# A change to a kernel

A Trainium2 kernel in raw Bass. Each change is traced through the code before it is run; then its result is given, and at the end why.

## The inputs

From the reference program:

~~~python
D_MODEL = 1024
BATCH = 1
SEQ = 512
DEPTH = 2
GRID_W = 64
CTX_LEN = 256
HEAD_DIM = 64
N_MIXERS = 4
GROUP_HEADS = D_MODEL // (N_MIXERS * HEAD_DIM)
GROUP_WIDTH = GROUP_HEADS * HEAD_DIM
KV_HEADS = GROUP_HEADS // 2
KV_WIDTH = KV_HEADS * HEAD_DIM
Q_BLOCK = 128
WINDOW = 128
ROPE_THETA = 10000.0
GLA_DK = HEAD_DIM // 2
GLA_KW = GROUP_HEADS * GLA_DK
GLA_GATE_RANK = 16
GLA_GATE_TAU = 16.0
GLA_CHUNK = 64
MLSTM_CHUNK = 64
D_FF = 4 * D_MODEL
N_MOD = 6
EPS = 1e-6
NEG = -1e30
IN_SPLITS = (GROUP_WIDTH, KV_WIDTH, KV_WIDTH,
             GROUP_WIDTH, KV_WIDTH, KV_WIDTH,
             GLA_KW, GLA_KW, GROUP_WIDTH, GROUP_WIDTH, 2 * GLA_GATE_RANK,
             GROUP_WIDTH, GROUP_WIDTH, GROUP_WIDTH, GROUP_WIDTH,
             2 * GROUP_HEADS, 2 * GROUP_HEADS)
IN_WIDTH = sum(IN_SPLITS)
kernel_name = 'hybrid_parallel_heads_dit_block'
_drawn_inputs = setup_inputs
def setup_inputs(seed: int = 0) -> dict:
    key = jax.random.key(seed)
    ks = jax.random.split(key, 24)
    f32 = jnp.float32
    nrm = lambda k, shape, s: jax.random.normal(k, shape, f32) * s
    D = D_MODEL
    return {
        'x': nrm(ks[0], (BATCH, SEQ, D), 1.0),
        'c': nrm(ks[1], (BATCH, D), 1.0),
        'ctx': nrm(ks[2], (BATCH, CTX_LEN, D), 1.0),
        'c_ctx': nrm(ks[3], (D,), 1.0),
        'w_mod': nrm(ks[4], (DEPTH, D, N_MOD * D), 0.5 * D ** -0.5),
        'b_mod': nrm(ks[5], (DEPTH, N_MOD * D), 0.02),
        'g_norm1': 1.0 + nrm(ks[6], (DEPTH, D), 0.02),
        'g_norm2': 1.0 + nrm(ks[7], (DEPTH, D), 0.02),
        'w_in': nrm(ks[8], (DEPTH, D, IN_WIDTH), D ** -0.5),
        'g_q_a': 1.0 + nrm(ks[9], (DEPTH, HEAD_DIM), 0.02),
        'g_k_a': 1.0 + nrm(ks[10], (DEPTH, HEAD_DIM), 0.02),
        'g_q_b': 1.0 + nrm(ks[11], (DEPTH, HEAD_DIM), 0.02),
        'g_k_b': 1.0 + nrm(ks[12], (DEPTH, HEAD_DIM), 0.02),
        'sink_b': nrm(ks[13], (DEPTH, GROUP_HEADS), 0.5),
        'w_gla_gate': nrm(ks[14], (DEPTH, 2, GLA_GATE_RANK, GLA_KW), GLA_GATE_RANK ** -0.5),
        'b_gla_gate': nrm(ks[15], (DEPTH, 2, GLA_KW), 0.1),
        'g_gla_out': 1.0 + nrm(ks[16], (DEPTH, HEAD_DIM), 0.02),
        'b_mlstm_i': nrm(ks[17], (DEPTH, 2, GROUP_HEADS), 0.1),
        'b_mlstm_f': 3.0 + nrm(ks[18], (DEPTH, 2, GROUP_HEADS), 0.5),
        'g_mlstm_out': 1.0 + nrm(ks[19], (DEPTH, HEAD_DIM), 0.02),
        'w_out': nrm(ks[20], (DEPTH, D, D), D ** -0.5),
        'w_mlp1': nrm(ks[21], (DEPTH, D, D_FF), D ** -0.5),
        'w_mlp2': nrm(ks[22], (DEPTH, D_FF, D), D_FF ** -0.5),
    }
def setup_inputs(seed=0):
    import zlib
    import numpy as np
    out = dict(_drawn_inputs(seed))
    spreads = {}
    factors = {'g_norm1': 6.718,
     'g_norm2': 4.381,
     'g_q_a': 8.0,
     'g_k_a': 8.0,
     'g_q_b': 8.0,
     'g_k_b': 8.0,
     'sink_b': 8.0,
     'b_gla_gate': 8.0,
     'g_gla_out': 8.0,
     'b_mlstm_i': 64.0,
     'g_mlstm_out': 64.0}
    for name, (base, spread) in spreads.items():
        noise = np.random.default_rng([zlib.crc32(name.encode()), seed]).standard_normal(out[name].shape)
        drawn = base * np.exp(spread * noise) if base else spread * noise
        out[name] = __import__('jax').numpy.asarray(drawn.astype(out[name].dtype))
    for name, factor in factors.items():
        out[name] = (out[name] * factor).astype(out[name].dtype)
    return out
~~~

## The kernel

This version passes the check below. Parts that the changes do not touch are left out, as marked.

~~~python
import numpy as np
import concourse.bass as bass
from concourse import mybir
F32 = mybir.dt.float32
F32R = mybir.dt.float32r
BF16 = mybir.dt.bfloat16
U8 = mybir.dt.uint8
ALU = mybir.AluOpType
ACT = mybir.ActivationFunctionType
AX_X = mybir.AxisListType.X
P = 128
D_MODEL = 1024
SEQ = 512
CTX = 256
T = SEQ + CTX
DEPTH = 2
GRID_W = 64
HD = 64
KD = D_MODEL // P
TILES = T // P
LAT_TILES = SEQ // P
GLA_DK = 32
GATE_RANK = 16
GLA_TAU = 16.0
# ... lines 25 to 30 left out
IN_SLOTS = 12
# ... lines 32 to 38 left out
FEATS = 13
G_OF = (0, 0, 1, 2, 2, 3)
# ... lines 41 to 57 left out
PREP_AT = 41
# ... lines 59 to 63 left out
GROUPS = [(s, m) for s in range(IN_SLOTS) for m in range(2) if (s, m) != (1, 1)]
VC_SLOT, VD_SLOT, VAB_SLOT, R_SLOT = 2, 5, 9, 10
LEVELS_AT = 22
IN_BANK = (4, 5, 6, 7, 6)
GATE_U = 4
# ... lines 69 to 76 stand in the diff
C_GROUP = C_HM + 8
C_KEEP = C_GROUP + 2
# ... lines 79 to 83 left out
V_CC = KD
V_L = 2 * KD
# ... lines 86 to 92 stand in the diff
class Tally:
    def __init__(self):
        self.n = 0
        self.term = None
    def add(self, k=1):
        self.n += k
        return self.at(0)
# ... lines 100 to 110 left out
def build(nc, x_in, ctx_in, w_big, w_mod, vecs, consts, gla_gate, rows, out):
    def place(name, off, shape, dt=F32):
        return nc.alloc_sbuf_tensor_at(name, [P] + list(shape), dt, offset=off)
    base = (nc.sbuf_base + 63) // 64 * 64
    cur = [base]
    def keep(name, shape, dt=F32):
        size = int(np.prod(shape)) * {F32: 4, F32R: 4, BF16: 2, U8: 1}[dt]
        off = cur[0]
        cur[0] += (size + 31) // 32 * 32
        return place(name, off, shape, dt)
    RX = cur[0]
# ... lines 122 to 127 left out
    cst = keep("cst", [C_KEEP])
    ones = keep("ones", [1])
    lmask = keep("lmask", [8, P], U8)
    ident_b = keep("ident_b", [P], BF16)
# ... lines 132 to 141 left out
    mod_acc_at = cur[0]
    mod_part = keep("mod_part", [WC])
    csw = keep("csw", [KD, 32])
    wg = keep("wg", [2, P])
    rowc = keep("rowc", [4 + 2 * 256])
    nsink = keep("nsink", [4])
    eps = keep("eps", [1])
# ... lines 149 to 154 stand in the diff
    dex = keep("dex", [2, TILES])
    mp = keep("mp", [TILES])
    mend = keep("mend", [TILES])
    dec = keep("dec", [TILES])
    dcb = keep("dcb", [4, TILES])
# ... lines 160 to 166 stand in the diff
    hm8 = cst[:, C_HM:C_HM + 4]
    row2 = cst[:, C_HM + 4:C_HM + 6]
    row4 = cst[:, C_HM + 4:C_HM + 8]
    TB = T * 4
    RH = cur[0]
    RS = RH + KD * TB
# ... lines 173 to 176 left out
    h_hi = place("h_hi", RH, [KD, T], F32R)
    h_lo = place("h_lo", RS, [KD, T], F32R)
# ... lines 179 to 192 left out
    ft = [None] * FEATS
    v_ab = place("v_ab", RU + 6 * TB, [TILES, 256])
    for i in range(6):
        ft[i] = place(f"ft{i}", RU + i * TB, [T])
    for i in range(6, FEATS):
        ft[i] = place(f"ft{i}", RU + (i + 2) * TB, [T])
# ... lines 199 to 229 left out
    op_hi1 = [place(f"op_hi1{r}", a, [4, HALF1], F32R) for r, a in enumerate(op1_at)]
    op_lo1 = [place(f"op_lo1{r}", a + OPB1, [4, HALF1], F32R) for r, a in enumerate(op1_at)]
    op_t1 = [place(f"op_t1{r}", a + OPB1, [4, HALF1]) for r, a in enumerate(op1_at)]
    t2b1 = place("t2b1", RV, [4, HALF1])
# ... lines 234 to 245 stand in the diff
    rs = place("rs", SPARE + 2 * P * 4, [2, 4])
    pre = [place(f"pre{d}", RU + d * TB, [T]) for d in range(2)]
    ls = [place(f"ls{d}", RU + (2 + d) * TB, [T]) for d in range(2)]
    ex = place("ex", RU + 2 * TB, [2, T])
# ... lines 250 to 277 left out
    ps = nc.alloc_psum_tensor("ps", [P, 4096], F32)
# ... lines 279 to 285 left out
    def bank(b, a=0, n=512):
        return ps[:, b * 512 + a:b * 512 + a + n]
    def heads_of(nt):
        return ps[:, 2048:4096].rearrange("p (h c) -> p h c", h=4)[:, :, 0:nt * P]
    def pair(g, a=0, n=1024):
        return bank(2 * (g % 2), a, n)
    S = {}
    def sem(name):
        if name not in S:
            S[name] = nc.alloc_semaphore(name)
        return S[name]
    def tile_landed(name):
        return sem(f"tile_landed{('11', '12', '21', '22').index(name)}")
    def cols(j, n=1):
        return slice(j * P, (j + n) * P)
# ... lines 301 to 320 left out
    def slot_landed(j):
        return sem(f"slot_landed{j}")
# ... lines 323 to 331 left out
    def lvec(l, i, n=1):
        b = (V_L if l == 0 else LV1_AT) + i
        return vcol[l][:, b:b + n]
    def att_pairs(l):
        js = (range(TILES), (0, 4, 1, 5, 2, 3)) if l == 0 else (range(LAT_TILES), range(LAT_TILES))
        return [(m, j, p) for m in range(2) for j in js[m] for p in range(2)]
    def pairs_to(l):
        return sum(len(att_pairs(i)) for i in range(l + 1))
    def key_span(m, j):
        if j >= LAT_TILES:
            return 512, [4, 5], []
        if m == 0:
            return 0, [0, 1, 2, 3, 4, 5], []
        k0, k1 = max(0, j - 1), min(LAT_TILES - 1, j + 1)
        n = k1 - k0 + 1
        lo = 512 - n * P
        masks = []
        if j > 0:
            masks.append((m_left, lo))
        if j < LAT_TILES - 1:
            masks.append((m_right, 512 - P))
        return lo, list(range(k0, k1 + 1)) + [4, 5], masks
# ... lines 354 to 363 left out
    def qk_of(d):
        return ps[:, 2 * 512:4 * 512].rearrange("p (f a b t) -> p a b f t", f=2, a=2, b=2)[:, d]
    def joins(l, s):
# ... lines 367 to 372 stand in the diff
    N_W = MLP_1
    def landed(w):
        if w == PROJ + 2:
            return slot_landed(7), 32
# ... lines 377 to 410 left out
    def n_q(l):
        return T if l < DEPTH - 1 else SEQ
    def token_tiles(l, s, m):
        if l == DEPTH - 1 and s >= R_SLOT:
            return 2 * m, 2
# ... lines 416 to 421 stand in the diff
        if GROUPS[g] in FEAT_OF:
            return sem("ft_ready"), FEATS * l + n_ft
        return sem("vt_ready"), 10 * l + len(done) - n_ft
# ... lines 425 to 431 left out
        at = level_half(bb[d], l, li, d)[:, :, h - 1 if d == 0 else 0]
        return bc(at, h)
    blk = nc.Block()
    with blk:
        @blk.sync
        def _(sp):
            sp.dma_start(vin[0:V_ALL, :], vecs[0:V_ALL, :]).then_inc(sem("c_landed"), 16)
            sp.dma_start(vin1[0:LV1, :], vecs[V_ALL:V_ALL + LV1, :]).then_inc(sem("c_landed"), 16)
            sp.dma_start(cst[:], consts[:, 0:C_KEEP]).then_inc(sem("c_landed"), 16)
# ... lines 441 to 445 left out
            def load_mod(idx, to=raw[1]):
                if mods.term is not None or mods.n > 0:
                    sp.wait_ge(sem("mod_summed"), mods.at(0))
                sp.dma_start(to[:], idx).then_inc(sem("mod_landed"), 16)
                mods.add()
            def load_w(idx, w):
# ... lines 452 to 459 left out
                sp.dma_start(raw_of(w)[:], idx).then_inc(landed(w)[0], 16)
# ... lines 461 to 480 left out
            for i in range(FIRST_MODS // 2):
                for j in (i, FIRST_MODS // 2 + i):
                    sp.dma_start(first_mod[j][:], mslot(j)).then_inc(slot_landed(j), 16)
# ... lines 484 to 492 left out
            for l in range(DEPTH):
                sp.dma_start(rowc[:], rows[l:l + 1, :].to_broadcast([P, rows.shape[1]])).then_inc(sem("lay_landed"), 16)
                sp.dma_start(wg[:], gla_gate[l]).then_inc(sem("lay_landed"), 16)
                w0, d0 = l * PROJ, l * LAYER_SLOTS
                for s in range(IN_SLOTS):
# ... lines 498 to 507 left out
                    if s < KEEP_PARTS:
                        ks = slice(s * KD // KEEP_PARTS, (s + 1) * KD // KEEP_PARTS)
                        sp.dma_start(x_keep.rearrange("p (k t) -> p k t", k=KD)[:, ks, :],
                                     xT[:, ks, :]).then_inc(sem("x_kept"), 16)
                if l == 0:
                    load_mod(mslot(out_mod(l, 0)))
                sp.wait_ge(sem("qk_ready"), 6 * (l + 1))
                sp.wait_ge(sem("x_kept"), 16 * KEEP_PARTS * (l + 1))
                sp.dma_start(xT[:], x_keep.rearrange("p (k t) -> p k t", k=KD)).then_inc(sem("x_back"), 16)
                load_w(wslot(d0 + IN_SLOTS + 2), w0 + IN_SLOTS + 2)
                if l == 0:
                    load_mod(mslot(out_mod(l, 1)))
                load_w(wslot(d0 + IN_SLOTS + 3), w0 + IN_SLOTS + 3)
                if l == DEPTH - 1:
# ... lines 522 to 525 left out
                    def op_store1(P_):
                        sp.wait_ge(sem("op_lo"), OP1 + 4 + P_)
                        for x, t in enumerate((op_hi1, op_lo1)):
                            sp.dma_start(op_cache1[P_, x].rearrange("p (k t) -> p k t", k=4),
                                         t[P_ % 3][:].bitcast(F32)).then_inc(slot_landed(P_ % 3), 16)
                    def op_load1(P_, q, q_before, P_before):
                        sp.wait_ge(sem("big_done"), big1(q_before, P_before, 1))
                        for x, t in enumerate((op_hi1, op_lo1)):
                            sp.dma_start(t[P_ % 3][:].bitcast(F32),
                                         op_cache1[P_, x].rearrange("p (k t) -> p k t", k=4)).then_inc(slot_landed(P_ % 3), 16)
# ... lines 536 to 704 left out
            def T_(name):
                return c.setdefault(name, Tally())
# ... lines 707 to 739 left out
                gp.wait_ge(sem("yc_ready"), TILES * l + nj)
# ... lines 741 to 773 left out
                gp.wait_ge(sem("scb_done"), pairs_to(l))
# ... lines 775 to 792 left out
        def _(act):
# ... lines 794 to 796 left out
            def T_(name):
                return c.setdefault(name, Tally())
# ... lines 799 to 813 left out
            def step(ins):
                ins.then_inc(sem("act_step"), 1)
                act.wait_ge(sem("act_step"), own.add())
# ... lines 817 to 931 left out
            def gla_step(l, q):
# ... lines 933 to 943 left out
                    act.wait_ge(sem("x_kept"), 16 * KEEP_PARTS * (l + 1))
# ... lines 945 to 975 left out
                elif q == 18:
                    act.wait_ge(sem("r_raw"), l + 1)
                    nc.scalar.activation(r1[64:128, :], r1[64:128, :], ACT.Exp).then_inc(sem("r_ready"), 1)
                    nc.scalar.activation(r2[:], r2[:], ACT.Exp).then_inc(sem("r_ready"), 1)
                    nc.scalar.activation(dec[:], dec[:], ACT.Exp).then_inc(sem("r_ready"), 1)
                elif q == 14:
                    act.wait_ge(sem("ex_raw"), l + 1)
                    nc.scalar.activation(ex[:], ex[:], ACT.Exp, scale=1.0 / GLA_TAU).then_inc(sem("ex_ready"), 1)
                    nc.scalar.activation(dex[:], dex[:], ACT.Exp, scale=1.0 / GLA_TAU).then_inc(sem("ex_ready"), 1)
# ... lines 985 to 1000 left out
                elif x == 12:
                    for d in range(2):
                        nc.scalar.activation(bb[d][:, 0:n], bb[d][:, 0:n], ACT.Exp,
                                             scale=1.0 / GLA_TAU).then_inc(sem("bexp_ready"), 1)
                elif LEVELS_AT + 16 <= q < LEVELS_AT + 16 + n // P // 2:
                    for j in (2 * (q - LEVELS_AT - 16), 2 * (q - LEVELS_AT - 16) + 1):
                        act.wait_ge(sem("oc_done"), TILES * l + j + 1)
                        nc.scalar.activation(y_c[:, j, :], bank(4 + j % 4, 0, 256), ACT.Copy).then_inc(sem("yc_ready"), 1)
                if q in (44, 45):
                    c_ = q - 44
                    j0, nt = halves(l)[c_]
                    act.wait_ge(sem("vt_ready"), 10 * l + 8)
# ... lines 1013 to 1022 left out
            def squares(l, i):
                n = prep_n(l, i)
                if i == 0:
                    act.wait_ge(sem("oc_done"), TILES * l + n_q(l) // P)
# ... lines 1027 to 1032 stand in the diff
                act.wait_ge(sem("msab_ready"), 6 * l + i + 1)
                nc.scalar.activation(rab[i % 3][:, 0:n], bank(4, 0, n), ACT.Ln, bias=eps[:, 0:1],
                                     scale=1.0 / HD).then_inc(sem("lnab_done"), 1)
                act.wait_ge(sem("lnab_done"), 6 * l + i + 1)
                nc.scalar.activation(rab[i % 3][:, 0:n], rab[i % 3][:, 0:n], ACT.Exp,
                                     scale=-0.5).then_inc(sem("rab_ready"), 1)
# ... lines 1039 to 1042 left out
            def mod_out(i):
                act.wait_ge(sem("mod_used"), FIRST_MODS + 1 + i)
                for m in range(2):
                    at = 2 * (FIRST_MODS + i) + m
# ... lines 1047 to 1052 stand in the diff
                for s in range(IN_SLOTS):
                    for m in range(2):
                        q = 4 * s + 2 * m
                        if pending is not None and (s, m) in GROUPS:
# ... lines 1057 to 1064 left out
                        if (s, m) in FEAT_OF:
# ... lines 1066 to 1068 left out
                            if f == 12:
                                ins = nc.scalar.activation(ft[f][:], pair(g, 0, T), ACT.Identity,
                                                           bias=lvec(l, LV_GB), scale=1.0)
                            else:
# ... lines 1073 to 1078 stand in the diff
            def attention(l):
                pairs = att_pairs(l)
                n = len(pairs)
# ... lines 1082 to 1095 stand in the diff
                    if n_lat == 0:
                        return
                    if u == 0:
                        act.wait_ge(sem("qk_ready"), 6 * (l + 1))
# ... lines 1100 to 1104 left out
                    act.wait_ge(sem("trb_done"), T_("trb").add())
                    nc.scalar.activation(probT[u % 2][:, 8:8 + n_lat, :], bank(6, 0, n_lat * P).rearrange(
                        "p (k t) -> p k t", t=P), ACT.Copy).then_inc(sem("eb_ready"), 1)
# ... lines 1108 to 1115 stand in the diff
                    if u >= 1:
                        evac(u - 1)
                    if GATE_U <= u < GATE_U + 3:
                        half = ro[:, 0:n_q(l) // P, 256:512]
                        if u == GATE_U:
                            act.wait_ge(sem("vt_ready"), 10 * (l + 1))
# ... lines 1122 to 1128 left out
                    if u == GATE_U + 2:
                        act.wait_ge(sem("msc_ready"), l + 1)
                        rsqrt_mean(ms_c[:, 0:n_q(l) // P * 4]).then_inc(sem("rstdc_ready"), 1)
                evac(n - 1)
                T_("nba").add(n), T_("nbb").add(n), T_("trc").add(n), T_("pv").add(n)
            def mlstm(l):
# ... lines 1135 to 1139 left out
                def decays(s):
                    for d in range(2):
# ... lines 1142 to 1145 left out
                        for h in range(4):
                            ins = nc.scalar.activation(wb[s % 2][:, d, h, :], bank(d, h * P, P), ACT.Exp,
                                                       bias=col[:, j, 0, d, h:h + 1], scale=-1.0)
                        ins.then_inc(sem("w_ready"), 1)
                def weigh_inter(s):
                    for d in range(2):
# ... lines 1152 to 1155 left out
                        for h in range(4):
                            ins = nc.scalar.activation(t1[:, d, h, :], bank(6 + h % 2, (2 * d + h // 2) * 65, 65), ACT.Copy,
                                                       scale=col[:, j, 1, d, h:h + 1])
# ... lines 1159 to 1395 left out
        def _(dve):
            c = {}
            def T_(name):
                return c.setdefault(name, Tally())
            big = Tally()
            own = Tally()
            def step(ins):
                ins.then_inc(sem("dve_step"), 1)
                dve.wait_ge(sem("dve_step"), own.add())
# ... lines 1405 to 1483 left out
            def norm(l, which, n_t):
# ... lines 1485 to 1534 left out
                low(KD - 1)
# ... lines 1536 to 1541 stand in the diff
                    for m in range(2):
                        q = 4 * s + 2 * m
                        if pending is not None and (s, m) in GROUPS:
# ... lines 1545 to 1548 left out
                            mod_copy(bank(7, 256 * (1 - m), WC), 2 - m)
                        elif in_mod(l, s, m) is not None:
# ... lines 1551 to 1556 stand in the diff
                                tokens(l, s, m)
                        row_at(l, q)
                        gla_step(l, q + 1)
                        row_at(l, q + 1)
                v.memset(vd1[:, :, :, 64:65], 1.0).then_inc(sem("vd_ones"), 1)
            def tokens(l, s, m):
# ... lines 1563 to 1569 stand in the diff
                elif s == VC_SLOT:
                    dst = vc[:, j0:j0 + n, :]
                elif s == VD_SLOT:
                    dst = vd1[:, j0:j0 + n, :, 0:64]
# ... lines 1574 to 1576 left out
                v.tensor_copy(dst, src).then_inc(sem("vt_ready"), 1)
            def gla_step(l, q):
# ... lines 1579 to 1602 left out
                    dve.wait_ge(sem("x_kept"), 16 * KEEP_PARTS * (l + 1))
# ... lines 1604 to 1623 left out
                elif 0 <= x < 16:
# ... lines 1625 to 1631 left out
                    if x == 3:
                        dve.wait_ge(sem("snap_ready"), 5 * (l + 1))
                        st = snap[:].rearrange("p d j (h c) -> p (d j) h c", c=64)
                        mask = hm8[:, 0:4].unsqueeze(1).unsqueeze(3).to_broadcast([P, 2 * TILES, 4, 64])
                        v.tensor_tensor(st, st, mask, ALU.mult).then_inc(sem("snap_masked"), 1)
# ... lines 1637 to 1643 left out
                if q in (44, 46):
                    c_ = (q - 44) // 2
                    j0, nt = halves(l)[c_]
# ... lines 1647 to 1649 left out
                i = q - PREP_AT
                if i == -1:
# ... lines 1652 to 1660 stand in the diff
                nj = n_q(l) // P
                half = ro[:, 0:nj, which * 256:(which + 1) * 256]
                gain = rowc[:, 4 + 256 * which:260 + 256 * which].unsqueeze(1).to_broadcast([P, nj, 256])
# ... lines 1664 to 1682 left out
            def decayed_q(l, li):
# ... lines 1684 to 1686 left out
                v.tensor_tensor(eq, ft[6][:, 0:n], eq, ALU.mult).then_inc(sem("lev_q"), 1)
            def merge(l, li, hf):
                j0, nt = halves(l)[hf]
# ... lines 1690 to 1718 left out
                    dve.wait_ge(sem("ft_ready"), FEATS * l + 3)
# ... lines 1720 to 1768 left out
                    dve.wait_ge(sem("rows_split"), l + 1)
# ... lines 1770 to 1776 stand in the diff
                    dve.wait_ge(sem("oc_done"), TILES * l + n_q(l) // P)
                if i >= 3:
# ... lines 1779 to 1787 stand in the diff
                dve.wait_ge(sem("turned"), 6 * l + i + 1)
                dve.wait_ge(sem("rab_ready"), 6 * l + i + 1)
                ins = v.tensor_tensor(ft[i][:, lat], rt[i % 3][:], rab[i % 3][:, lat], ALU.mult)
# ... lines 1791 to 1793 left out
                ins.then_inc(sem("qk_ready"), 1)
            def attention(l):
                pairs = att_pairs(l)
# ... lines 1797 to 1820 stand in the diff
                    if u >= 2:
# ... lines 1822 to 1825 left out
                def sums(jj):
                    m, _, _ = pairs[2 * jj]
                    jp = jj % 2
                    dve.wait_ge(sem("exp_done"), e0 + 4 * jj + 4)
# ... lines 1830 to 1832 left out
                    v.reciprocal(rs[:, jp], psum_e[:, jp, :]).then_inc(sem("rs_ready"), 1)
                def tile_out(jj):
                    m, j, _ = pairs[2 * jj]
                    dve.wait_ge(sem("bc_done"), T_("bc").add())
                    step(v.tensor_copy(bcr[:], bank(7, 256, 256).rearrange("p (a t) -> p a t", a=2)))
# ... lines 1838 to 1846 stand in the diff
                        sums(u // 2 - 1)
# ... lines 1848 to 1852 left out
                    if u == GATE_U:
                        nj = n_q(l) // P
                        dve.wait_ge(sem("sqc_ready"), 2 * l + 1)
                        v.tensor_reduce(ms_c[:, 0:nj * 4], sq_c[:, 0:nj, :].rearrange("p j (h c) -> p (j h) c", c=64),
                                        AX_X, ALU.add).then_inc(sem("msc_ready"), 1)
# ... lines 1858 to 2316 left out
                dve.wait_ge(sem("x_back"), 16 * (l + 1))
# ... lines 2318 to 2399 left out
        def _(pe):
            c = {}
            def T_(name):
                return c.setdefault(name, Tally())
# ... lines 2404 to 2519 left out
            def gla_step(l, q):
                if q in (8, 9):
                    d = q - 8
                    if d == 0:
                        pe.wait_ge(sem("ft_ready"), FEATS * l + 3)
# ... lines 2525 to 2540 left out
                elif q in (18, 19):
                    if q == 18:
                        pe.wait_ge(sem("ktc_ready"), 2 * (l + 1))
                        pe.wait_ge(sem("vt_ready"), 10 * l + 2)
# ... lines 2545 to 2554 left out
                    level(l, q - LEVELS_AT)
                elif 16 <= q - LEVELS_AT < 16 + n_q(l) // P // 2:
# ... lines 2557 to 2563 stand in the diff
                    j = ORDER[d][s]
                    ins = mm(bank(IN_BANK[s], d * 256, 256), ktc[d][:, cols(j)], vc[:, j, :], start=True, stop=True)
                ins.then_inc(sem("u_done"), 1)
            def level(l, x):
                li, hf = x // 2, x % 2
                j0, nt = halves(l)[hf]
# ... lines 2570 to 2586 left out
            def gla_out(l, j):
# ... lines 2588 to 2591 left out
                elif j >= 4:
                    pe.wait_ge(sem("yc_ready"), TILES * l + j - 3)
# ... lines 2594 to 2600 left out
            def mean_squares(l, i):
# ... lines 2602 to 2605 left out
                ins = mm(bank(4), block, r[:, 0:SEQ], start=True, stop=True)
# ... lines 2607 to 2620 stand in the diff
                for s in range(IN_SLOTS):
                    r = wts.n % 2
                    for m in range(2):
# ... lines 2624 to 2634 left out
                        if s > 0 and g >= 2:
                            pe.wait_ge(*evacuated(l, g - 2))
                        if (s, m) == (0, 0):
                            feature_pair(0, r, (h_hi, h_lo), (n_q(l), T), (sem("h_ready"), h0),
# ... lines 2639 to 2644 left out
                        else:
                            j0, n = token_tiles(l, s, m)
# ... lines 2647 to 2657 stand in the diff
            def attention(l):
                pairs = att_pairs(l)
# ... lines 2660 to 2710 stand in the diff
                    m, j, p = pairs[u]
                    _, keys, _ = key_span(m, j)
                    n_lat = len(keys) - 2
# ... lines 2714 to 2726 left out
                    if p == 1:
                        jp = u // 2 % 2
# ... lines 2729 to 2736 left out
                def keys_out():
                    for a, w in ((0, 4), (4, 2)):
                        for j in range(a, a + w):
                            for p_ in range(2):
# ... lines 2741 to 2750 stand in the diff
                    if u >= 1:
# ... lines 2752 to 2755 left out
            def mlstm(l):
                def rows_out(s):
                    for d in range(2):
                        j = ORDER[d][s]
                        mk = (p_after, p_before)[d]
# ... lines 2761 to 3086 left out
    at, c = {}, 0
    for n, w in names:
        at[n] = np.arange(c, c + w)
# ... lines 3090 to 3102 left out
def _out_rows():
    pairs = [np.arange(256 * m + 64 * h, 256 * m + 64 * h + 64) for m in range(2) for h in (0, 2, 1, 3)]
    return np.concatenate(pairs + [np.arange(512, D_MODEL)])
def _constants():
    c = np.zeros((P, C_ALL), np.float32)
# ... lines 3108 to 3118 stand in the diff
    row = (t // GRID_W).astype(np.float32)
    col = (t % GRID_W).astype(np.float32)
# ... lines 3121 to 3127 stand in the diff
            c[32 * h:32 * h + 32, C_HM + h] = 1.0
    for i in range(4):
# ... lines 3130 to 3140 left out
def kernel(**inputs):
# ... lines 3142 to 3145 left out
    slots, mods, vrows, gate, row_list = [], [], [a["c"][0].reshape(KD, P), a["c_ctx"].reshape(KD, P)], [], []
    for l in range(DEPTH):
# ... lines 3148 to 3159 left out
        if l > 0:
            vrows.append(a["b_mod"][l - 1].reshape(48, P)[48 - KD:])
# ... lines 3162 to 3167 stand in the diff
        gate.append(g)
        row_list.append(np.concatenate([a["sink_b"][l], np.tile(a["g_gla_out"][l], 4), np.tile(a["g_mlstm_out"][l], 4)]))
# ... lines 3170 to 3179 left out
~~~

## The check

Each version is built for the chip and then run in the instruction-level simulator with its race detector on. The run must end, and the outputs must be finite and agree with the reference within bounds. A version can fail by a data race, a semaphore race, a deadlock, NaN or inf, wrong values, a read of memory that it has not written, or a refusal by the build. The simulator fills memory that was never written with NaN and refuses most reads of bytes that still belong to an earlier tile.

## Change 1, to the kernel above

~~~diff
--- before.py
+++ after.py
@@ -69,8 +69,8 @@
 Q_FEATS = (0, 1, 3, 4, 6, 8, 9)
 ORDER = ((4, 5, 0, 1, 2, 3), (5, 4, 3, 2, 1, 0))
 LEVELS = (64, 32, 16, 8, 4, 2, 1)
-C_IDENT, C_BLOCK, C_SWAP = 0, P, 2 * P
-C_COS = 3 * P
+C_IDENT, C_BLOCK = 0, P
+C_COS = 2 * P
 C_SIN = C_COS + SEQ
 C_SEL = C_SIN + SEQ
 C_HM = C_SEL + 8
@@ -86,7 +86,8 @@
 LV_BMOD, LV_G1, LV_G2, LV_GB = 0, 48, 56, 64
 LV_GQK = 65
 LV_BG = 69
-LV = 71
+LV_GSW = 71
+LV = 75
 V_ALL = V_L + LV
 LV1_AT = KD
 LV1 = LV1_AT + LV
@@ -149,6 +150,7 @@
     mx = keep("mx", [2, 2])
     nb = keep("nb", [2, 2])
     gqk = keep("gqk", [4])
+    gqk_swap = keep("gqk_swap", [4])
     se = keep("se", [2, 4])
     es = keep("es", [2, 4])
     psum_e = keep("psum_e", [2, 4])
@@ -160,7 +162,6 @@
     col = keep("col", [TILES, 2, 4, 4])
     ident = cst[:, C_IDENT:C_IDENT + P]
     block = cst[:, C_BLOCK:C_BLOCK + P]
-    swap = cst[:, C_SWAP:C_SWAP + P]
     cos = cst[:, C_COS:C_COS + SEQ]
     sin = cst[:, C_SIN:C_SIN + SEQ]
     sel = cst[:, C_SEL:C_SEL + 8]
@@ -234,12 +235,12 @@
     s2_buf = place("s2_buf", RU + 2 * HB1 + KD * WC * 4, [KD, WC])
     mlp_raw1 = {"11": raw[1], "12": raw[0], "21": raw21, "22": raw22}
     h_mlps, op_his, op_los = (h_mlp, h_mlp1), (op_hi, op_hi1), (op_lo, op_lo1)
-    gswap = place("gswap", mod_acc_at, [P])
     ms_c = place("ms_c", mod_acc_at + 512, [TILES * 4])
     ms_d = place("ms_d", mod_acc_at + 640, [TILES * 4])
     rab = [place(f"rab{i}", RX + i * TB, [T]) for i in range(3)]
     rt = [place(f"rt{i}", RX + 3 * TB + i * 2048, [SEQ]) for i in range(3)]
-    st = [place(f"st{i}", RX + 5 * TB + i * 2048, [SEQ]) for i in range(2)]
+    st = [place(f"st{i}", RX + 5 * TB + i * 2048, [SEQ]) for i in range(3)]
+    prob_first = place("prob_first", RX, [2, T])
     prob = [place(f"prob{i}", RS + 6 * i * TB, [2, T]) for i in range(2)]
     probT = [place(f"probT{i}", RS + (2 + 2 * i) * TB, [12, P]) for i in range(2)]
     bcr = place("bcr", SPARE, [2, P])
@@ -367,6 +368,8 @@
         return reads(l, s) and s < END_S and ORDER[0][s] in ORDER[1][2 * l:s]
     def join_n(l, s, d):
         return 2 * sum(joins(a, b) for a in range(l + 1) for b in range(TILES) if (a, b) < (l, s)) + d + 1
+    def swap_landed(l, i):
+        return slot_landed(3 + i % 3), 16 + 32 * (2 * l + i // 3 + 1)
     def inflow_d(d):
         return bank(4 + d, 260, 130).rearrange("p (b c) -> p b c", b=2)
     MLP_1 = 2 * PROJ
@@ -416,6 +419,10 @@
         return ((0, 4), (4, 2))[m]
     def group_of(s, m):
         return GROUPS.index((s, m))
+    def group_at(g, a, n):
+        return ps[:, 6 * 512 + a:6 * 512 + a + n] if g == len(GROUPS) - 1 else pair(g, a, n)
+    def prob_of(u):
+        return prob[u % 2] if u else prob_first
     def evacuated(l, g):
         done = GROUPS[:g + 1]
         n_ft = sum(q in FEAT_OF for q in done)
@@ -1027,6 +1034,8 @@
                 act.wait_ge(sem("ft_ready"), FEATS * l + 8 + i)
                 if i >= 3:
                     act.wait_ge(sem("qk_ready"), 6 * l + i - 2)
+                for x in range(2):
+                    nc.scalar.dma_start(st[i % 3][x::2, :], ft[i][1 - x::2, 0:SEQ]).then_inc(swap_landed(l, i)[0], 16)
                 nc.scalar.activation(rab[i % 3][:, 0:n], ft[i][:, 0:n], ACT.Square).then_inc(sem("sqab_ready"), 1)
             def roots(l, i):
                 n = prep_n(l, i)
@@ -1047,6 +1056,14 @@
                     ins = nc.scalar.activation(modall[:, 2 * at:2 * at + 2], bank(6, 2 * m, 2), ACT.Identity,
                                                bias=lvec(0, LV_BMOD + at), scale=1.0)
                 ins.then_inc(sem("mod_out"), 1)
+            def probs(l, u, hb, a0, b0):
+                m, j, p = att_pairs(l)[u]
+                lo, _, _ = key_span(m, j)
+                jp = u // 2 % 2
+                act.wait_ge(*((sem("nba_ready"), a0 + u + 1), (sem("nbb_ready"), b0 + u + 1))[hb])
+                nc.scalar.activation(prob_of(u)[:, hb, 0:T - lo], bank(2 * hb, lo, T - lo), ACT.Exp,
+                                     bias=nb[:, u % 2, hb:hb + 1], scale=1.0,
+                                     accum_out=psum_e[:, jp, 2 * p + hb:2 * p + hb + 1]).then_inc(sem("exp_done"), 1)
             def in_proj(l):
                 scale = {6: GLA_DK ** -0.5, 10: HD ** -0.5, 11: HD ** -0.5}
                 pending = None
@@ -1073,6 +1090,9 @@
                                 ins = nc.scalar.activation(ft[f][:, 0:n], pair(g, 0, n), ACT.Copy,
                                                            scale=scale.get(f, 1.0))
                             ins.then_inc(sem("ft_ready"), 1)
+                        if (s, m) == GROUPS[-1]:
+                            probs(l, 0, 0, T_("nba").n, T_("nbb").n)
+                            probs(l, 0, 1, T_("nba").n, T_("nbb").n)
                         if m == 1:
                             split_hi(l * PROJ + s + 2)
                         gla_step(l, q + 1)
@@ -1082,14 +1102,6 @@
                 a0, b0 = T_("nba").n, T_("nbb").n
                 v0 = T_("pv").n
                 act.wait_ge(sem("big_done"), big.at(0))
-                def probs(u, hb):
-                    m, j, p = pairs[u]
-                    lo, _, _ = key_span(m, j)
-                    jp = u // 2 % 2
-                    act.wait_ge(*((sem("nba_ready"), a0 + u + 1), (sem("nbb_ready"), b0 + u + 1))[hb])
-                    nc.scalar.activation(prob[u % 2][:, hb, 0:T - lo], bank(2 * hb, lo, T - lo), ACT.Exp,
-                                         bias=nb[:, u % 2, hb:hb + 1], scale=1.0,
-                                         accum_out=psum_e[:, jp, 2 * p + hb:2 * p + hb + 1]).then_inc(sem("exp_done"), 1)
                 def evac(u):
                     m, j, _ = pairs[u]
                     n_lat = len(key_span(m, j)[1]) - 2
@@ -1108,8 +1120,9 @@
                 for u, (m, j, p) in enumerate(pairs):
                     if u >= 2:
                         act.wait_ge(sem("trc_done"), T_("trc").n + u - 1)
-                    probs(u, 0)
-                    probs(u, 1)
+                    if u:
+                        probs(l, u, 0, a0, b0)
+                        probs(l, u, 1, a0, b0)
                     if m == 1 and p == 1:
                         nc.scalar.activation(es[:, u // 2 % 2, :], se[:, u // 2 % 2, :],
                                              ACT.Exp).then_inc(sem("es_ready"), 1)
@@ -1536,6 +1549,24 @@
                 if first:
                     make_masks()
                 T_("hf").add(KD)
+            def maxima(l, u, hb, sa0, sb0, e0):
+                m, j, p = att_pairs(l)[u]
+                lo, _, _ = key_span(m, j)
+                h = p + 2 * hb
+                ready = sem("nbb_ready" if hb else "nba_ready")
+                dve.wait_ge(*((sem("sca_done"), sa0 + u + 1), (sem("scb_done"), sb0 + u + 1))[hb])
+                if u >= 2:
+                    dve.wait_ge(sem("exp_done"), e0 + 2 * u - 2)
+                if m == 0:
+                    v.tensor_reduce(nb[:, u % 2, hb:hb + 1], bank(2 * hb, lo, T - lo), AX_X, ALU.max,
+                                    negate=True).then_inc(ready, 1)
+                else:
+                    step(v.tensor_reduce(mx[:, u % 2, hb:hb + 1], bank(2 * hb, lo, T - lo), AX_X, ALU.max,
+                                         negate=True))
+                    step(v.tensor_tensor(nb[:, u % 2, hb:hb + 1], mx[:, u % 2, hb:hb + 1], nsink[:, h:h + 1],
+                                         ALU.min))
+                    v.tensor_tensor(se[:, u // 2 % 2, 2 * p + hb:2 * p + hb + 1], nb[:, u % 2, hb:hb + 1], rowc[:, h:h + 1],
+                                    ALU.add).then_inc(ready, 1)
             def in_proj(l):
                 pending = None
                 for s in range(IN_SLOTS):
@@ -1551,6 +1582,9 @@
                             sum_n.add()
                             mod_n.add()
                         gla_step(l, q)
+                        if (s, m) == GROUPS[-1]:
+                            maxima(l, 0, 0, T_("sca").n, T_("scb").n, T_("exp").n)
+                            maxima(l, 0, 1, T_("sca").n, T_("scb").n, T_("exp").n)
                         if (s, m) in GROUPS:
                             big.add()
                             if (s, m) not in FEAT_OF:
@@ -1563,7 +1597,7 @@
                 g = group_of(s, m)
                 dve.wait_ge(sem("big_done"), big.at(0))
                 j0, n = token_tiles(l, s, m)
-                src = pair(g, 0, n * 256).rearrange("p (j c) -> p j c", j=n)
+                src = group_at(g, 0, n * 256).rearrange("p (j c) -> p j c", j=n)
                 if s == VAB_SLOT:
                     dve.wait_ge(sem("qe_ready"), 2 * (l + 1))
                     dst = v_ab[:, j0:j0 + n, :]
@@ -1652,9 +1686,6 @@
                     gains(l)
                 if 0 <= i < 6:
                     turned(l, i)
-                if -1 <= i < 5:
-                    v.tensor_scalar(gswap[:], swap, gqk[:, G_OF[i + 1]:G_OF[i + 1] + 1], None,
-                                    ALU.mult).then_inc(sem("gswap_ready"), 1)
                 if 1 <= i < 7:
                     normed(l, i - 1)
             def gate_gain(l, which):
@@ -1770,7 +1801,10 @@
             def gains(l):
                 g4 = lvec(l, LV_GQK, 4)
                 v.tensor_scalar(gqk[:, 0:4:2], g4[:, 0:4:2], HD ** -0.5, None, ALU.mult)
-                step(v.tensor_copy(gqk[:, 1:4:2], g4[:, 1:4:2]))
+                v.tensor_copy(gqk[:, 1:4:2], g4[:, 1:4:2])
+                s4 = lvec(l, LV_GSW, 4)
+                v.tensor_scalar(gqk_swap[:, 0:4:2], s4[:, 0:4:2], HD ** -0.5, None, ALU.mult)
+                step(v.tensor_copy(gqk_swap[:, 1:4:2], s4[:, 1:4:2]))
                 v.tensor_scalar(nsink[:], rowc[:, 0:4], -1.0, None, ALU.mult)
             def turned(l, i):
                 if i == 0:
@@ -1779,9 +1813,10 @@
                     dve.wait_ge(sem("qk_ready"), 6 * l + i - 2)
                 v.scalar_tensor_tensor(rt[i % 3][:], ft[i][:, 0:SEQ], gqk[:, G_OF[i]:G_OF[i] + 1], cos,
                                        ALU.mult, ALU.mult)
-                dve.wait_ge(sem("rot_done"), 6 * l + i + 1)
-                step(v.tensor_tensor(st[i % 2][:], bank(6 + i % 2), sin, ALU.mult))
-                v.tensor_tensor(rt[i % 3][:], rt[i % 3][:], st[i % 2][:], ALU.add).then_inc(sem("turned"), 1)
+                dve.wait_ge(*swap_landed(l, i))
+                step(v.scalar_tensor_tensor(st[i % 3][:], st[i % 3][:], gqk_swap[:, G_OF[i]:G_OF[i] + 1], sin,
+                                            ALU.mult, ALU.mult))
+                v.tensor_tensor(rt[i % 3][:], rt[i % 3][:], st[i % 3][:], ALU.add).then_inc(sem("turned"), 1)
             lat, ctx_ = slice(0, SEQ), slice(SEQ, T)
             def normed(l, i):
                 g = gqk[:, G_OF[i]:G_OF[i] + 1]
@@ -1797,24 +1832,6 @@
                 n = len(pairs)
                 sa0, sb0 = T_("sca").n, T_("scb").n
                 e0, tc0, v0 = T_("exp").n, T_("trc").n, T_("pv").n
-                def maxima(u, hb):
-                    m, j, p = pairs[u]
-                    lo, _, _ = key_span(m, j)
-                    h = p + 2 * hb
-                    ready = sem("nbb_ready" if hb else "nba_ready")
-                    dve.wait_ge(*((sem("sca_done"), sa0 + u + 1), (sem("scb_done"), sb0 + u + 1))[hb])
-                    if u >= 2:
-                        dve.wait_ge(sem("exp_done"), e0 + 2 * u - 2)
-                    if m == 0:
-                        v.tensor_reduce(nb[:, u % 2, hb:hb + 1], bank(2 * hb, lo, T - lo), AX_X, ALU.max,
-                                        negate=True).then_inc(ready, 1)
-                    else:
-                        step(v.tensor_reduce(mx[:, u % 2, hb:hb + 1], bank(2 * hb, lo, T - lo), AX_X, ALU.max,
-                                             negate=True))
-                        step(v.tensor_tensor(nb[:, u % 2, hb:hb + 1], mx[:, u % 2, hb:hb + 1], nsink[:, h:h + 1],
-                                             ALU.min))
-                        v.tensor_tensor(se[:, u // 2 % 2, 2 * p + hb:2 * p + hb + 1], nb[:, u % 2, hb:hb + 1], rowc[:, h:h + 1],
-                                        ALU.add).then_inc(ready, 1)
                 def evac(u):
                     if u == 0:
                         dve.wait_ge(sem("qk_ready"), 6 * (l + 1))
@@ -1838,9 +1855,9 @@
                     v.tensor_tensor(yT_ab[:, 2 * m:2 * m + 2, cols(j)], bank(7, 0, 256).rearrange(
                         "p (a t) -> p a t", a=2), bcr[:], ALU.mult).then_inc(sem("yab_ready"), 1)
                 for u in range(n + 2):
-                    if u < n:
-                        maxima(u, 0)
-                        maxima(u, 1)
+                    if 0 < u < n:
+                        maxima(l, u, 0, sa0, sb0, e0)
+                        maxima(l, u, 1, sa0, sb0, e0)
                     if 1 <= u <= n:
                         evac(u - 1)
                     if u >= 2 and u % 2 == 0:
@@ -2557,7 +2574,6 @@
                     gla_out(l, 2 * (q - LEVELS_AT - 16))
                     gla_out(l, 2 * (q - LEVELS_AT - 16) + 1)
                 elif 0 <= q - PREP_AT < 6:
-                    turn(l, q - PREP_AT)
                     mean_squares(l, q - PREP_AT)
             def inflows(s):
                 for d in range(2):
@@ -2607,14 +2623,32 @@
                 if n_q(l) == T or i not in Q_FEATS:
                     ins = mm(bank(5, 0, CTX), block, r[:, SEQ:T], start=True, stop=True)
                 ins.then_inc(sem("msab_ready"), 1)
-            def turn(l, i):
-                if i == 0:
-                    pe.wait_ge(sem("yc_ready"), TILES * l + n_q(l) // P)
-                if i >= 2:
-                    pe.wait_ge(sem("turned"), 6 * l + i - 1)
-                pe.wait_ge(sem("gswap_ready"), 6 * l + i + 1)
-                pe.wait_ge(sem("ft_ready"), FEATS * l + 8 + i)
-                mm(bank(6 + i % 2), gswap[:], ft[i][:, 0:SEQ], start=True, stop=True).then_inc(sem("rot_done"), 1)
+            def scores(l, u, e0):
+                m, j, p = att_pairs(l)[u]
+                lo, keys, masks = key_span(m, j)
+                qf, kf = ft[3 * m + p], ft[3 * m + 2]
+                ra, rb = slice(0, 64), slice(64, 128)
+                if masks:
+                    for hb in range(2):
+                        if u >= 1:
+                            pe.wait_ge(sem("exp_done"), e0 + 2 * u - 1 + hb)
+                        for x_, (mk, at) in enumerate(masks):
+                            mm(bank(2 * hb, at, P), ident_b[:], mk[:], start=(x_ == 0), stop=False,
+                               skip_group_check=True)
+                elif u >= 1:
+                    pe.wait_ge(sem("exp_done"), e0 + 2 * u - 1)
+                ins_a = mm(bank(1, 0, CTX), qf[ra, cols(j)], kf[ra, SEQ:T], start=True, stop=True)
+                if u >= 1 and not masks:
+                    pe.wait_ge(sem("exp_done"), e0 + 2 * u)
+                if lo < 512:
+                    k0 = keys[0] * P
+                    mm(bank(2, lo, 512 - lo), qf[rb, cols(j)], kf[rb, k0:k0 + 512 - lo], start=not masks,
+                       stop=True, skip_group_check=bool(masks))
+                    ins_a = mm(bank(0, lo, 512 - lo), qf[ra, cols(j)], kf[ra, k0:k0 + 512 - lo],
+                               start=not masks, stop=True, skip_group_check=bool(masks))
+                ins_a.then_inc(sem("sca_done"), 1)
+                mm(bank(3, 0, CTX), qf[rb, cols(j)], kf[rb, SEQ:T], start=True, stop=True).then_inc(
+                    sem("scb_done"), 1)
             def in_proj(l):
                 h0 = T_("h").n
                 pending = False
@@ -2647,11 +2681,15 @@
                             for j in range(j0, j0 + n):
                                 for k in range(KD):
                                     for q, (w, hl) in enumerate(passes(r)):
-                                        ins = mm(pair(g, (j - j0) * 256, 256), (h_hi, h_lo)[hl][:, k, cols(j)],
+                                        ins = mm(group_at(g, (j - j0) * 256, 256), (h_hi, h_lo)[hl][:, k, cols(j)],
                                                  w[:, k, :], start=(k == 0 and q == 0),
                                                  stop=(k == KD - 1 and q == 2))
                                 if j == j0 + n // 2 - 1:
                                     gla_step(l, 4 * s + 2 * m)
+                                    if (s, m) == GROUPS[-1]:
+                                        pe.wait_ge(sem("qk_ready"), 6 * l + 3)
+                                        pe.wait_ge(*evacuated(l, g - 1))
+                                        scores(l, 0, T_("exp").n)
                             ins.then_inc(sem("big_done"), 1)
                             gla_step(l, 4 * s + 2 * m + 1)
                 T_("h").add(KD)
@@ -2660,51 +2698,23 @@
                 n = len(pairs)
                 e0, y0 = T_("exp").n, T_("yab").n
                 ec0 = T_("ec").n
-                pe.wait_ge(sem("qk_ready"), T_("qk").add(6))
-                pe.wait_ge(sem("vt_ready"), 10 * (l + 1))
-                def scores(u):
-                    m, j, p = pairs[u]
-                    lo, keys, masks = key_span(m, j)
-                    qf, kf = ft[3 * m + p], ft[3 * m + 2]
-                    ra, rb = slice(0, 64), slice(64, 128)
-                    if masks:
-                        for hb in range(2):
-                            if u >= 1:
-                                pe.wait_ge(sem("exp_done"), e0 + 2 * u - 1 + hb)
-                            for x_, (mk, at) in enumerate(masks):
-                                mm(bank(2 * hb, at, P), ident_b[:], mk[:], start=(x_ == 0), stop=False,
-                                   skip_group_check=True)
-                    elif u >= 1:
-                        pe.wait_ge(sem("exp_done"), e0 + 2 * u - 1)
-                    ins_a = mm(bank(1, 0, CTX), qf[ra, cols(j)], kf[ra, SEQ:T], start=True, stop=True)
-                    if u >= 1 and not masks:
-                        pe.wait_ge(sem("exp_done"), e0 + 2 * u)
-                    if lo < 512:
-                        k0 = keys[0] * P
-                        mm(bank(2, lo, 512 - lo), qf[rb, cols(j)], kf[rb, k0:k0 + 512 - lo], start=not masks,
-                           stop=True, skip_group_check=bool(masks))
-                        ins_a = mm(bank(0, lo, 512 - lo), qf[ra, cols(j)], kf[ra, k0:k0 + 512 - lo],
-                                   start=not masks, stop=True, skip_group_check=bool(masks))
-                    ins_a.then_inc(sem("sca_done"), 1)
-                    mm(bank(3, 0, CTX), qf[rb, cols(j)], kf[rb, SEQ:T], start=True, stop=True).then_inc(
-                        sem("scb_done"), 1)
                 def transposes(u):
                     m, j, p = pairs[u]
                     lo, keys, _ = key_span(m, j)
                     n_lat = len(keys) - 2
                     pe.wait_ge(sem("exp_done"), e0 + 2 * u + 1)
                     for t in range(n_lat):
-                        ins = nc.tensor.transpose(bank(4, t * P, P), prob[u % 2][:, 0, cols(t)], ident)
+                        ins = nc.tensor.transpose(bank(4, t * P, P), prob_of(u)[:, 0, cols(t)], ident)
                     if n_lat:
                         ins.then_inc(sem("tra_done"), 1)
                     for t in range(2):
-                        nc.tensor.transpose(bank(5, t * P, P), prob[u % 2][:, 0, cols(n_lat + t)], ident)
+                        nc.tensor.transpose(bank(5, t * P, P), prob_of(u)[:, 0, cols(n_lat + t)], ident)
                     pe.wait_ge(sem("exp_done"), e0 + 2 * u + 2)
                     for t in range(2):
-                        ins = nc.tensor.transpose(bank(5, (2 + t) * P, P), prob[u % 2][:, 1, cols(n_lat + t)], ident)
+                        ins = nc.tensor.transpose(bank(5, (2 + t) * P, P), prob_of(u)[:, 1, cols(n_lat + t)], ident)
                     ins.then_inc(sem("trc_done"), 1)
                     for t in range(n_lat):
-                        ins = nc.tensor.transpose(bank(6, t * P, P), prob[u % 2][:, 1, cols(t)], ident)
+                        ins = nc.tensor.transpose(bank(6, t * P, P), prob_of(u)[:, 1, cols(t)], ident)
                     if n_lat:
                         ins.then_inc(sem("trb_done"), 1)
                 def values(u):
@@ -2741,10 +2751,13 @@
                                 ins = nc.tensor.transpose(bank(j // 2, j % 2 * 256 + p_ * P, P),
                                                           ft[10 + p_][:, cols(j)], ident)
                         ins.then_inc(sem("kd_done"), 1)
-                scores(0)
                 for u in range(n):
                     if u + 1 < n:
-                        scores(u + 1)
+                        if u == 0 or pairs[u][0] != pairs[u + 1][0]:
+                            pe.wait_ge(sem("qk_ready"), 6 * (l + 1))
+                        scores(l, u + 1, e0)
+                    if u == 0:
+                        pe.wait_ge(sem("vt_ready"), 10 * (l + 1))
                     if u == n - 1:
                         pe.wait_ge(sem("exp_done"), e0 + 2 * n)
                         keys_out()
@@ -3108,11 +3121,6 @@
     p = np.arange(P)
     c[:, C_IDENT:C_IDENT + P] = np.eye(P)
     c[:, C_BLOCK:C_BLOCK + P] = (p[:, None] // HD == p[None, :] // HD)
-    sw = np.zeros((P, P), np.float32)
-    e = np.arange(0, P, 2)
-    sw[e + 1, e] = -1.0
-    sw[e, e + 1] = 1.0
-    c[:, C_SWAP:C_SWAP + P] = sw
     t = np.arange(SEQ)
     n_freq = HD // 4
     inv = np.float32(ROPE_THETA) ** (-np.arange(n_freq, dtype=np.float32) / np.float32(n_freq))
@@ -3121,7 +3129,7 @@
     ang = np.concatenate([row[:, None] * inv, col[:, None] * inv], axis=-1).astype(np.float32)
     idx = (p % HD) // 2
     c[:, C_COS:C_COS + SEQ] = np.cos(ang).T[idx]
-    c[:, C_SIN:C_SIN + SEQ] = np.sin(ang).T[idx]
+    c[:, C_SIN:C_SIN + SEQ] = np.where(p % 2 == 0, -1, 1)[:, None] * np.sin(ang).T[idx]
     for d in range(2):
         for h in range(4):
             c[32 * d + h, C_SEL + 4 * d + h] = 1.0
@@ -3162,6 +3170,7 @@
         vrows += [a["b_mod"][l].reshape(48, P), a["g_norm1"][l].reshape(KD, P), a["g_norm2"][l].reshape(KD, P), gb]
         vrows += [np.tile(a[n][l], 2)[None] for n in ("g_q_a", "g_k_a", "g_q_b", "g_k_b")]
         vrows.append(a["b_gla_gate"][l])
+        vrows += [np.tile(a[n][l].reshape(-1, 2)[:, ::-1].reshape(-1), 2)[None] for n in ("g_q_a", "g_k_a", "g_q_b", "g_k_b")]
         g = np.zeros((P, 2, P), np.float32)
         g[16:32, 0] = a["w_gla_gate"][l, 0]
         g[48:64, 1] = a["w_gla_gate"][l, 1]
~~~

### Trace

1. The diff, in order.
 - Constants: `C_SWAP` goes and `C_COS` moves down. `LV_GSW = 71`, `LV = 75`.
 - SBUF: `gqk_swap` is added, and `swap` and `gswap` go. `st` becomes three tiles at `RX + 5 * TB`. `prob_first` [2, T] is placed at `RX`.
 - Helpers: `swap_landed` (slots 3 to 5), `group_at` (bank 6 for the last group), `prob_of`.
 - ACT: two DMAs in `squares`; `probs` is hoisted and its unit 0 runs inside `in_proj`.
 - DVE: `maxima` is hoisted with unit 0 in `in_proj`; `gains` and `turned` change; `gswap` writes go.
 - PE: `turn` goes; `scores(l, 0, ...)` runs inside the last projection group; the waits in `attention` move.
 - Host: the swap matrix goes, sine gets a sign, four gain rows are added.
 - The sync engine block has no hunk.

2. Vector rows. The per-layer rows are 48 + 8 + 8 + 1 = 65, four gains reach 69, two gate biases reach 71, four swapped gains reach 75. `V_ALL` = 16 + 75 = 91 and `LV1` = 83, both at most 128 partitions. The counts agree.

3. Rotation arithmetic. The old matrix had `sw[e + 1, e] = -1.0` and `sw[e, e + 1] = 1.0`, so even outputs took minus the odd input times the odd gain. The new DMA gives `st[p] = ft[p^1]`, `gqk_swap` holds the gain of `p^1`, and the sign is -1 for even p. The result is the same, and the `HD ** -0.5` factor sits on the same columns 0 and 2.

4. Swap DMA semaphores. Each i issues two DMAs, +32. With a base of 16 from the `first_mod` load, the targets are: l=0 i=0, 16+32 = 48; l=0 i=3, 80; l=1 i=0, 112; l=1 i=3, 144. Each target is the full sum of everything issued. Within a layer, the next pair on the slot waits `qk_ready` at 6l+i-2, which follows `turned(i-3)`, so increments of the two pairs do not mix. Other users of slots 3 to 5 are in left-out lines; the printed ones are the first mods, and `op_store1` and `op_load1` use slots 0 to 2.

5. Swap DMA data. The source `ft[i]` is covered by the `ft_ready` wait. Its in-place overwrite in `normed(i)` comes after `turned(i)`, which waits `swap_landed`. The three `st` tiles take 6144 bytes = 2 TB, so they end at RX + 7 TB. ACT has waited `x_kept` at line 944 before touching that region. Reuse at i=3 follows `qk_ready`. This closes.

6. Bank 6 for the last group. `GROUPS` has 23 entries, so g = 22 is (11, 1). `token_tiles` gives two tiles in either layer, so the group fills columns 0 to 511 of bank 6, exactly one bank. Does bank 6 still hold gla output j=2, now that `turn`'s wait on `yc_ready` is gone? PE waits `evacuated(l, 20)`. If group (10, 1) is a token group, as `R_SLOT` suggests, DVE evacuates it after `gla_step(l, 42)`, which contains `normed(l, 0)` and so needs `rab_ready` from ACT. ACT's `y_c` copies are issued at q = 38 to 40. The placing of `roots` is left out, but `squares(l, 0)` waits the whole `oc_done`. Nothing printed shows a conflict.

7. Banks 0 to 3 for `scores(l, 0)`. Group 20 used bank 0, and group 21 at most banks 2 and 3. PE has waited for both evacuations before the call. The operands are `ft[0]` and `ft[2]`; `qk_ready >= 6 * l + 3` covers features 0 to 2. This closes.

8. Can the new waits lock? PE, mid-group 22, needs `qk_ready` 6l+3, which comes from `normed(2)` at DVE q = 44. That needs the mean squares PE issued at q = 43. Group 21 is evacuated by DVE at q = 44 as well. DVE `maxima` at q = 46 needs `sca_done`, which PE issues without DVE's q = 46 work. ACT `probs` follows its `gla_step(l, 46)`; whether `roots(4)` is issued by then depends on left-out lines. No printed cycle.

9. `prob_first` against `rab`. It spans RX to RX + 2 TB, that is 6144 bytes over `rab[0]` and `rab[1]`. The last readers are `normed(3)` and `normed(4)`, DVE q = 45 and 46, both ahead of `maxima` on the in-order DVE. ACT waits `nba_ready` and `nbb_ready` from `maxima`. `rab[2]`, still needed by `normed(5)`, begins at RX + 2 TB and is not touched. This closes.

10. `prob_first` against the x tile. The sync engine does `sp.wait_ge(sem("qk_ready"), 6 * (l + 1))`, then the `x_kept` wait, then `sp.dma_start(xT[:], x_keep...)`. The placement of `xT` falls in left-out lines 122 to 127, right after `RX = cur[0]`. The printed use fits x at RX: ACT and DVE wait `x_kept` before the prep tiles at `RX`, and x is reloaded only once all six features have used them. The reload covers KD * TB = 24576 bytes, all of `prob_first`.
 Does `qk_ready` = 6(l+1) imply that `prob_first` is consumed? The sixth increment is `normed(5)` at DVE q = 47. It follows `maxima`, but waits for nothing from the exponentials' completion or from the transposes. PE reads `prob_of(0)` in `transposes(0)`, after its own wait on `qk_ready` 6(l+1), after `scores(l, 1)` and after the `vt_ready` wait. Thus the same semaphore value releases the DMA that overwrites RX and the path to the transposes that read it.
 The ACT write is not ordered with the DMA either: sync waits on no `exp_done` before the reload. In the old code unit 0 used `prob[0]` at `RS`, outside RX, so this wait was enough then.

11. Is there an indirect order? The preceding sync work includes weight loads, the `rowc` and `wg` loads, the x saves and, at l=0, mod loads. The printed waits among these name `mod_summed`, not `trc_done`, `tra_done` or `trb_done`. A raw weight buffer being freed by its projection says nothing of attention's first transposes. The DMA and PE run independently, so nothing printed orders the pair, in either layer.

12. The rest. Hoisted `T_` bases keep their values between `in_proj` and `attention`, since no printed add lies between. `scores(l, u + 1)` waits full `qk_ready` at u = 0 and when m changes. `vt_ready` comes before `values`. These close.

13. Weighing. The one fault is the `x_back` DMA into the x tile against the exponential write and the transpose reads of `prob_first`. It rests on `xT` lying at RX, which the waits around it support. It needs no unusual schedule, since no edge exists; wrong values could follow, but the race detector would report first. The forecast is a data race.

Verdict before the run: it fails with a data race (chance of passing: 10 in 100).

### Result

The version failed with a data race.

~~~text
RaceCondition: Single-core race (core 0)
WRITE(xT_49) without proper synchronization with prior op WRITE(prob_first_187) which is Activation instruction #165, but this WRITE is only synchronized with Activation instructions through #164. The current op is SDMA packets on HWDGE queue of SP (qSPDynamicHW) engines 0,1,2,3,4,5,6,7,8,9,10,11,12,13,14,15 (#47 on engine 0).
Prior Instruction I-1468 : ACT Activation wait:S[nba_ready]>=1 out=[dt.float32@prob_first_187_set:[[1536, 128], [1, 768]], dt.float32@psum_e_84_set:[[8, 128], [1, 1]]] in=[dt.float32@ps_set:[[4096, 128], [1, 768]], dt.float32@nb_79_set:[[4, 128], [1, 1]], 1, 0] func=ActivationFunctionType.Exp  update:S[exp_done]++1
Current Instruction I-301 :  SP DMACopy wait:S[x_kept]>=48 out=[dt.float32@xT_49_set:[[6144, 128], [1, 6144]]] in=[dt.float32@x_keep_set:[[6144, 128], [1, 6144]]] queue=qSPDynamicHW mode=Copy oob_is_err=True cce_op=AluOpType.bypass single_packet=False ant_dge_precooked=True  update:S[x_back]+=16
~~~

## Trying a fix

Step 10 found this fault: DMA I-301 writes `xT_49`, ordered only through Activation instruction #164, while exponential I-1468, #165, writes `prob_first_187`. A repair that leaves `prob_first` at `RX` must hold the reload past both that write and the last transpose read of unit 0, signalled by `trb_done`, in either layer.

~~~diff
--- before.py
+++ after.py
@@ -520,4 +520,5 @@
                     load_mod(mslot(out_mod(l, 0)))
                 sp.wait_ge(sem("qk_ready"), 6 * (l + 1))
+                sp.wait_ge(sem("trb_done"), 1 + sum(len(key_span(m, j)[1]) > 2 for i in range(l) for m, j, _ in att_pairs(i)))
                 sp.wait_ge(sem("x_kept"), 16 * KEEP_PARTS * (l + 1))
                 sp.dma_start(xT[:], x_keep.rearrange("p (k t) -> p k t", k=KD)).then_inc(sem("x_back"), 16)
~~~

The new counts are 1 and 17, since layer 0 has 16 units with latent keys. Each names the last transpose of unit 0, which follows both exponentials. A lock would need PE to want a later sync load before that transpose; the printed waits want none. The risks are another user of `trb_done`, or a bank 6 or slot-semaphore conflict in left-out lines. A pass is more likely than not. Chance of passing: 77 in 100.

The patched version passed the check.

The pass confirms that the wait on `trb_done` closes the reported overlap and that the counts 1 and 17 lock nothing; the patched version was not run on a chip. It cures the fault. It gives up the overlap of the x reload, and of the sync loads behind it, with the path to unit 0's last transpose. No part of the change is undone. That nothing else raises `trb_done` rests on left-out lines; the run fits it.

## Why change 1 failed

A DMA's write needs an order after every earlier access of the same bytes by a compute engine, reads included; the message bears this out for the exponential's write, and the Trainium skill's overview calls unsynchronized access to the same memory a real hazard. Before the change, `prob[0]` at `RS` kept unit 0's exponentials out of the refilled region, so the sixth `qk_ready` was enough. On a chip the DMA could replace probabilities before the transposes, or a late exponential could damage the reloaded x (not run).

The trace in hindsight. The forecast was right. Step 10 decided it, and step 11 closed the search for an indirect order. The position of `xT` was inferred from left-out lines; the message confirms that the two tiles overlap. Step 4's base of 16 and sole use of slots 3 to 5, and the order around `roots` in steps 6 and 8, also rested on left-out lines. The patched version keeps all of these, and its pass settles them for the simulator. The transpose reads are a second side of the same fault; the message names the exponential's write, and the `trb_done` wait covers both.

To carry over. When a buffer is moved into a region that a DMA or another engine later overwrites, check that the order of that later write covers the new tile's last writer and last reader, not only the tiles that lived there before.
